# A change to a kernel

A Trainium2 kernel in raw Bass. Each change is traced through the code before it is run; then its result is given, and at the end why.

## The inputs

From the reference program:

~~~python
D_MODEL = 1024
BATCH = 1
SEQ = 256
DEPTH = 2
N_A_LAYERS = DEPTH // 2
N_B_LAYERS = DEPTH - N_A_LAYERS
CONV_WIDTH = 31
FOX_HEADS = 16
FOX_HEAD_DIM = D_MODEL // FOX_HEADS
MEM_LEN = 256
MEM_HEADS = 4
MEM_HEAD_DIM = D_MODEL // MEM_HEADS
D_FF = 4 * D_MODEL
Q_BLOCK = 128
RMS_EPS = 1e-6
LN_EPS = 1e-5
DEPTH_2 = 1
GLA_HEADS = 4
GLA_DK = D_MODEL // 16
GLA_DV = D_MODEL // 8
GLA_LOWRANK = 16
GLA_TAU = 16.0
GLA_CHUNK = 64
MOBA_HEADS = 4
MOBA_DH = 128
MOBA_BLOCK = 256
MOBA_TOPK = 3
MOBA_QCHUNK = 32
NUM_BUCKETS = 32
MAX_DISTANCE = 128
MAX_EXACT = NUM_BUCKETS // 2
D_FF_2 = 2816
FFN_RES = 0.5
EPS = 1e-6
N_MOD = 9
GLA_QK_W = GLA_HEADS * GLA_DK
GLA_V_W = GLA_HEADS * GLA_DV
MOBA_W = MOBA_HEADS * MOBA_DH
IN_SIZES = (GLA_QK_W, GLA_QK_W, GLA_V_W, GLA_LOWRANK, GLA_V_W, MOBA_W, MOBA_W, MOBA_W, D_MODEL, D_MODEL)
IN_WIDTH = sum(IN_SIZES)
_drawn_inputs = setup_inputs
def setup_inputs(seed=0):
    out = dict(first_inputs(seed))
    for name, value in second_inputs(seed + 1).items():
        if name != "x":
            out[name + "_2"] = value
    return out
def setup_inputs(seed=0):
    import zlib
    import numpy as np
    out = dict(_drawn_inputs(seed))
    spreads = {}
    factors = {'norm_mix_g': 2.958,
     'norm_mem_g': 8.0,
     'norm_memsrc_g': 8.0,
     'conv_pw1_b': 7.222,
     'conv_dw_b': 3.766,
     'conv_ln_g': 2.925,
     'conv_ln_b': 8.0,
     'kv_norm_g': 5.936,
     'b_ada_2': 6.522,
     'norm_ff1_2': 7.2,
     'norm_mix_2': 4.668,
     'b_gla_lr_2': 8.0,
     'gla_norm_2': 8.0,
     'rel_bias_2': 4.323,
     'norm_ff2_2': 7.532}
    for name, (base, spread) in spreads.items():
        noise = np.random.default_rng([zlib.crc32(name.encode()), seed]).standard_normal(out[name].shape)
        drawn = base * np.exp(spread * noise) if base else spread * noise
        out[name] = __import__('jax').numpy.asarray(drawn.astype(out[name].dtype))
    for name, factor in factors.items():
        out[name] = (out[name] * factor).astype(out[name].dtype)
    return out
~~~

## The kernel

This version passes the check below. Parts that the changes do not touch are left out, as marked.

~~~python
from contextlib import ExitStack
import numpy as np
import concourse.bass as bass
from concourse import mybir
F32 = mybir.dt.float32
F32R = mybir.dt.float32r
BF16 = mybir.dt.bfloat16
ACT = mybir.ActivationFunctionType
ALU = mybir.AluOpType
AX = mybir.AxisListType
P = 128
D = 1024
T = 256
KT = D // P
PAIRS = KT // 2
TT = T // P
# ... lines 17 to 20 left out
TAPS = 31
# ... lines 22 to 24 left out
G_HEADS = 4
RMS_EPS = 1e-6
LN_EPS = 1e-5
RING = 4
# ... lines 29 to 31 left out
SEGMENT = KT
N_MOD = 9
HALF = D // 2
# ... lines 35 to 41 stand in the diff
    ("pw2_b", KT), ("kv", KT), ("final1", KT), ("ffa", KT), ("mixn", KT), ("ffb", KT),
    ("final2", KT), ("gla", 1), ("ada_b", N_MOD * KT), ("fgate", HEADS),
    ("rms_eps", 1), ("ln_eps", 1), ("eps_sq", 1),
# ... lines 45 to 52 left out
    def __init__(self, name, kind, chunks, elems, per_acc=1):
        self.name, self.kind, self.chunks, self.elems, self.per_acc = name, kind, chunks, elems, per_acc
        self.accs = chunks // per_acc
        self.native = name in NATIVE
def plan():
# ... lines 58 to 76 left out
    begun = {True: 0, False: 0}
# ... lines 78 to 83 left out
        if not s.native and s.name not in RESIDUALS + WHOLE + MEMORY:
# ... lines 85 to 102 left out
STAGE = {s.name: s for s in PLAN}
# ... lines 104 to 117 left out
    return 0 if name in FOLDED and p == LAST else p % 2
def fold_count(name, n):
    return 2 * FOLDED.index(name) + n
# ... lines 121 to 127 stand in the diff
ATTENTIONS = [("mem0", MEM_HEADS, MEM_HEADS), ("fox", HEADS, HEADS // 2), ("mem1", MEM_HEADS, MEM_HEADS),
              ("moba", G_HEADS, G_HEADS)]
ADA_STAGES = [("down0", range(14))] + [
# ... lines 131 to 134 left out
ADA_TILE = {slot: m for m, slot in enumerate(ADA_SLOTS)}
assert len(ADA_SLOTS) == N_MOD * KT
def elems_of(n):
    return next(s.elems for s in PLAN if not s.native and s.base <= n < s.base + s.chunks)
# ... lines 139 to 148 left out
    return sum(STAGE[n].accs for n in names[:names.index(stage)])
# ... lines 150 to 160 left out
def program(nc, dram, out):
    ctx = ExitStack()
    with ctx:
# ... lines 164 to 171 left out
        wsplit = place("wsplit", [P, RING, 2, KT * 256], F32R)
# ... lines 173 to 178 left out
        hA = place("hA", [P, KT, 2 * T], F32R)
# ... lines 180 to 196 left out
        def phased(name, shape, kb, dt=F32):
            return place(name, shape, dt, at=region + int(kb * KB))
# ... lines 199 to 201 left out
        gain_sq = place("gain_sq", [P, KT, P], at=hA_at)
        mem_h = [phased("mem_h0", [P, KT, T], 0), phased("mem_h1", [P, KT, T], 16)]
        mk0 = phased("mk0", [P, KT, T], 24)
        mv0 = phased("mv0", [P, TT, D], 32)
        upad = phased("upad", [P, KT, PAD + T], 40)
        conv = phased("conv", [P, KT, T], 49)
        taps = phased("taps", [P, TAPS, KT], 57)
        mu = phased("mu", [P, T], 58)
        relrep = place("relrep", [BUCKETS + 1, 2, G_HEADS, P], F32R, at=hA_at + 8 * KB)
        onehot = place("onehot", [BUCKETS + 1, SKEW], at=hA_at + 12 * KB)
        onehot_r = place("onehot_r", [BUCKETS + 1, SKEW], F32R, at=hA_at + 14 * KB)
        relT = phased("relT", [BUCKETS + 1, G_HEADS], 57.96875)
# ... lines 214 to 256 left out
        acc = pb("acc", [P, 2, 2, 2 * T])
        score = pb("score", [P, 2, TT, T])
        turned = pb("turned", [P, TT, T])
        stat = pb("stat", [P, 2, T])
        skew_dram = nc.dram_tensor("skew_dram", (G_HEADS, P, SKEW), F32, kind="Internal").ap()
        spill_dram = nc.dram_tensor("spill_dram", (2, KT // 2, P, 2 * T), F32, kind="Internal").ap()
        sems = {}
        def S(name):
            if name not in sems:
                sems[name] = ctx.enter_context(nc.semaphore(name))
# ... lines 267 to 272 stand in the diff
            return mu[:] if name == "mem" else rstd[:]
        raw_loaded = [S(f"raw_loaded{i}") for i in range(RING)]
# ... lines 275 to 278 left out
        def groups(eng, n_chunks, body, unroll=RING, lead=0, tail=0, begun=0):
            first = lead
            last = max(first, (n_chunks - tail) // unroll * unroll)
            if last - first < 2 * unroll:
                first = last = begun
            for c in range(begun, first):
# ... lines 285 to 301 left out
        def _(sp):
            def load_x(p):
                sp.dma_start(x[:, 2 * p:2 * p + 2, :], dram["xT"][:, 2 * p:2 * p + 2, :]).then_inc(x_loaded[p], 16)
            def load_first(p):
                part = slice(2 * p * T, (2 * p + 2) * T)
                sp.dma_start(raw[:, 0, part], dram["pw1"][0, :, part]).then_inc(first_loaded[p], 16)
            def load(st, c, known):
                slot = (st.base + known) % RING
                n = st.ring + known - RING
                if n >= 0:
                    prev = next(s for s in PLAN if s.ring <= n < s.ring + s.chunks)
                    sp.wait_ge(S("native_done" if prev.native else "w_lo"), c + (st.ring - RING - prev.ring + prev.base + 1))
# ... lines 314 to 321 left out
            for c in range(1, RING):
                load(PLAN[0], c, c)
                if c == 1:
                    for tensor, name in ((taps, "taps"), (ident, "ident"), (onehot, "onehot"), (relT, "relT"),
                                         (mask_bf, "mask")):
                        sp.dma_start(tensor[:], dram[name]).then_inc(S("consts_loaded"), 16)
            sp.dma_start(mem_h[1][:], dram["memT"]).then_inc(S("mem_loaded"), 16)
# ... lines 329 to 355 left out
        def _(pe):
            def weights_ready(st, c):
                pe.wait_ge(S("w_hi"), c + (st.base + 1))
                pe.wait_ge(S("w_lo"), c + (st.base + 1))
            def acc_free(st, a, known_a):
                if st.name == "pw2" and known_a < 2:
                    pe.wait_ge(S("memory_kept"), 2 * KT - 1 + known_a)
                elif st.native and st.base + known_a >= KT + 2:
                    pe.wait_ge(S("memory_kept"), a + (st.base - KT - 1))
# ... lines 365 to 373 left out
            def native(name, h, ready=None, after=None, inside={}):
                st = STAGE[name]
                for c in range(st.chunks):
                    n = st.base + c
                    slot, par = n % RING, n % 2
                    if st.ring + c > 0:
                        pe.wait_ge(raw_loaded[slot], 16 * ((st.ring + c) // RING + 1))
                    acc_free(st, c, c)
                    for kt in range(KT):
                        if (c, kt) in inside:
                            inside[c, kt]()
                        if st.ring + c == 0 and kt % 2 == 0:
                            pe.wait_ge(first_loaded[kt // 2], 16)
                        if c == 0 and ready and kt in ready:
                            pe.wait_ge(*ready[kt])
                        for j in range(2):
                            w = raw[:, slot, kt * T:(kt + 1) * T]
                            lhs, rhs = (w[:, j * P:(j + 1) * P], h[:, kt, :])
                            if st.kind == "rows":
                                lhs, rhs = h[:, kt, j * P:(j + 1) * P], w
                            mm = nc.tensor.matmul(acc[:, par, j, 0:T], lhs, rhs, start=kt == 0, stop=kt == KT - 1)
# ... lines 395 to 408 stand in the diff
                            hi, lo = (hA[:, kt, i * T + tt * P:i * T + (tt + 1) * P] for i in range(2))
                            nc.tensor.matmul(dst, hi, w, start=kt == 0, stop=False, skip_group_check=True)
                            nc.tensor.matmul(dst, hi, lo_w, start=False, stop=False, skip_group_check=True)
                            mm = nc.tensor.matmul(dst, lo, w, start=False, stop=kt == KT - 1, skip_group_check=True)
                    mm.then_inc(S("chunk_done"), 1)
            def chunk_cols(st, slot, par, h, kts, cols_of, start, stop, ready):
                for i, kt in enumerate(kts):
# ... lines 416 to 418 left out
                    for j, at in cols_of(i):
                        mm = block_cols(acc[:, par, j, :], wsplit[:, slot, 0, at:at + P],
# ... lines 421 to 423 left out
            def whole_tile(dst, w, lo_w, h, start, stop):
                nc.tensor.matmul(dst, w, h[:, 0, :], start=start, stop=False, skip_group_check=True)
                nc.tensor.matmul(dst, w, h[:, 1, :], start=False, stop=False, skip_group_check=True)
                return nc.tensor.matmul(dst, lo_w, h[:, 0, :], start=False, stop=stop, skip_group_check=True)
# ... lines 428 to 435 left out
            def open_part(name, h, c, p, ready, after=None):
# ... lines 437 to 442 left out
                for kt in (2 * p, 2 * p + 1):
                    for sem, value in ready.get(kt, []):
                        pe.wait_ge(sem, value)
                    for j in range(2):
                        at = kt * 2 * P + j * P
                        dst = open_acc(st, c)[:, j, :]
                        w, lo_w = wsplit[:, slot, 0, at:at + P], wsplit[:, slot, 1, at:at + P]
# ... lines 450 to 454 left out
                if p == PAIRS - 1:
                    mm.then_inc(S("chunk_done"), 1)
                    if after:
                        after(c)
            def linear(name, h, ready, after=None, steps=False, parts=False, begun=()):
# ... lines 460 to 527 left out
                def part(c, p):
# ... lines 529 to 605 left out
            def residual(name, h, ready, norm, parts=(), begun=()):
# ... lines 607 to 609 left out
                def after(c):
# ... lines 611 to 723 left out
            def relative_biases(c):
                if c == 0:
                    pe.wait_ge(S("consts_loaded"), 16 * 5)
# ... lines 727 to 735 left out
            def ln_mean():
                pe.wait_ge(S("rel_copied"), G_HEADS)
                ln_sum(LN_MEAN)
            def ln_sum(folds):
                pe.wait_ge(S("ln_folded"), folds)
                for j in range(2):
                    mm = nc.tensor.matmul(stat[:, 0, :], ones[:], tsum[:, 0, j, :], start=j == 0, stop=j == 1)
# ... lines 743 to 752 stand in the diff
            residual("memo0", hM, memory_tiles(0), "ff0", begun=MEMORY_OPEN.values())
            linear("up0", hA, pair_ready(norm_base("ff0")))
            residual("down0", hid, {2 * c: [(S("up_lo"), c + 1)] for c in range(KF // 2)}, "fox")
            nb = norm_base("fox")
            def fox_chunk(name):
                ready = pair_ready(nb) if name == "k0" else pair_ready(nb + PAIRS) if name == "q0" else None
                return linear(f"fox{name}", hB if name[0] == "q" else hA, ready, steps=True)[1]
            _, fox_gates = linear("foxf", hA, None, steps=True)
# ... lines 761 to 921 left out
            def behind_mixing(stage):
                def after(c):
# ... lines 924 to 969 left out
        def _(act):
            def wait(sem, value):
                act.wait_ge(S(sem), value)
            def split_hi(st, c, known):
                n = st.base + known
                slot = n % RING
                act.wait_ge(raw_loaded[slot], (c - known) * (16 // RING) + 16 * (ring_of(n) // RING + 1))
                if n >= RING:
                    wait("chunk_done", c + (st.base - RING + 1))
                nc.scalar.activation(wsplit[:, slot, 0, 0:elems_of(n)], raw[:, slot, 0:elems_of(n)],
                                     ACT.Copy).then_inc(S("w_hi"), 1)
# ... lines 981 to 1019 left out
            def memory_out(name, dest, after=None):
                st = STAGE[name]
                for c in range(st.chunks):
                    n = st.base + c
                    wait("native_done" if st.native else "chunk_done", n + 1)
                    nc.scalar.activation(dest(c), acc[:, n % 2, :, 0:T], ACT.Copy).then_inc(S("memory_kept"), 1)
                    if after:
                        after(c)
# ... lines 1028 to 1039 left out
            def norm_hi(name, dest, which=0, shift=None, pairs=range(PAIRS)):
                nb = norm_base(name) + PAIRS * which
                for p in pairs:
# ... lines 1043 to 1048 left out
                    for j in range(2):
# ... lines 1050 to 1054 left out
                        last = nc.scalar.activation(dest[:, 2 * p + j, 0:T], tsum[:, p % 2, j, :], ACT.Identity,
                                                    bias=0.0 if shift is None else mod[:, at:at + 1])
# ... lines 1057 to 1125 left out
            def hidden_hi(name, dest):
                def post(c, known):
                    wait(f"{hidden_kind(name)}_r", c + (hidden_base(name) + 1))
                    par = (STAGE[name].acc_base + known) % 2
                    if dest is hid and name.startswith("up"):
                        out_ap = hid[:].rearrange("p (c j) t -> p c j t", j=2)[:, c, :, 0:T]
                        nc.scalar.activation(out_ap, tsum[:, par, :, :], ACT.Copy).then_inc(S(f"{hidden_kind(name)}_hi"), 1)
                    else:
                        nc.scalar.activation(dest[:, c, 0:T], tsum[:, par, 0, :],
                                             ACT.Copy).then_inc(S(f"{hidden_kind(name)}_hi"), 1)
# ... lines 1136 to 1152 left out
            def attention(name, scale, prob, probT, dest, leads=(), between={}):
# ... lines 1154 to 1157 left out
                def exps(h):
# ... lines 1159 to 1161 left out
                    for qt in range(TT):
                        at = 2 * h + qt
                        last = nc.scalar.activation(prob[:, h % 2, qt, :], score[:, h % 2, qt, :], ACT.Exp,
                                                    bias=small[:, 1, at:at + 1], scale=scale,
                                                    accum_out=small[:, 2, at:at + 1])
                    last.then_inc(S("att_exp"), 1)
                def out_hi(g):
                    wait("att_out", b + per_group * (g + 1))
                    nc.scalar.activation(dest(g * tiles, tiles), stat[:, 0:tiles, :], ACT.Copy).then_inc(S("att_hi"), 1)
# ... lines 1171 to 1176 left out
                for h in range(n_heads):
# ... lines 1178 to 1185 left out
                    nc.scalar.activation(dst, src, ACT.Copy).then_inc(S("att_turned"), 1)
# ... lines 1187 to 1196 left out
            def log_sigmoid(z, za_, zl_, sem, first):
# ... lines 1198 to 1200 left out
                nc.scalar.activation(zl_, za_, ACT.Exp, scale=-1.0).then_inc(S(sem + "_ln"), 1)
                wait(sem + "_ln", 2)
                nc.scalar.activation(za_, zl_, ACT.Ln, bias=1.0).then_inc(S(sem + "_ln"), 1)
            act.dma_start(cols[:], dram["cols"]).then_inc(S("cols_loaded"), 16)
# ... lines 1205 to 1209 left out
            wait("cols_loaded", 16)
            nc.scalar.activation(rstd[:, 0:1], col("rms_eps"), ACT.Ln).then_inc(S("log_table"), 1)
            norm_root("mix0")
            def memory_gain(layer, kts):
                for kt in kts:
                    if layer == 0:
                        wait("mem_scaled", kt // 2 + 1)
                    else:
                        wait("mem_h", kt + 1)
                    nc.scalar.activation(mem_h[layer][:, kt, :], mem_h[1][:, kt, :], ACT.Copy,
                                         scale=col(f"src{layer}", kt)).then_inc(S("mem_h"), 1)
            def glu(c):
                wait("acc_summed", c + 1)
                nc.scalar.activation(upad[:, c, PAD:PAD + T], tsum[:, c % 2, 1, :], ACT.Sigmoid,
                                     bias=col("pw1_b", KT + c)).then_inc(S("pw1_sig"), 1)
                if c in (1, 2):
                    for into, p in ((aux[:, 0, :, :], 0), (aux[:, 1, :, :], 1)) if c == 1 else ((lowp[:], 3), (aux[:, 1, :, :], 2)):
# ... lines 1227 to 1229 left out
                        nc.scalar.activation(into, mem_h[1][:, 2 * p:2 * p + 2, :], ACT.Square).then_inc(S("norm_sq"), 1)
                elif c == 4:
                    log_table("mem")
                    norm_root("mem")
                elif c == 5:
                    memory_gain(0, range(KT))
            for c in range(KT):
                glu(c)
            wait("consts_loaded", 16 * 5)
            for h in range(G_HEADS):
                last = nc.scalar.activation(relrep[:, 0, h, :], relT[:, h:h + 1].to_broadcast([BUCKETS + 1, P]), ACT.Copy)
            last.then_inc(S("rel_spread"), 1)
            nc.scalar.activation(onehot_r[:], onehot[:], ACT.Copy).then_inc(S("rel_spread"), 1)
            wait("cond_loaded", 16)
            nc.scalar.activation(ada_w[:].rearrange("p a d -> p (a d)"), cact[:], ACT.Sigmoid).then_inc(S("cond_sig"), 1)
            nc.scalar.activation(ident_bf[:], ident[:], ACT.Copy).then_inc(S("ident_bf"), 1)
            def copy_biases(c):
                row = rel_rows[:, c, :]
                wait("rel_made", c + 1)
                nc.scalar.activation(row, [turned, stat][c % 2][:].rearrange("p a t -> p (a t)"),
                                     ACT.Copy, scale=float(P) ** 0.5).then_inc(S("rel_copied"), 1)
                wait("rel_copied", c + 1)
                act.dma_start(skew_dram[c], row).then_inc(S("skew_stored"), 16)
                if c == 3:
                    memory_gain(1, range(KT))
            def spill_out(which):
                def after(c):
                    i = which * (KT // 2) + c
                    wait("memory_kept", KT + i + 1)
                    act.dma_start(spill_dram[which, c], spill[:, c % 2, :]).then_inc(spilled[c % 2], 16)
                    beside[which, c]()
                return after
# ... lines 1262 to 1268 left out
            def ln_squares(pairs):
                for p in pairs:
                    wait("ln_centred", p + 1)
                    if p >= 2:
                        wait("ln_folded", LN_MEAN + 1)
                    nc.scalar.activation(aux[:, p % 2, :, :], conv[:, 2 * p:2 * p + 2, :],
                                         ACT.Square).then_inc(S("ln_sq"), 1)
# ... lines 1276 to 1279 left out
            def ln_hi(p):
                wait("ln_r", p + 1)
                nc.scalar.activation(hM[:, 2 * p:2 * p + 2, 0:T], tsum[:, p % 2, :, :], ACT.Copy).then_inc(S("ln_hi"), 1)
            def ln_silu(p):
# ... lines 1284 to 1286 left out
                for j in range(2):
                    kt = 2 * p + j
                    nc.scalar.activation(aux[:, p % 2, j, :], conv[:, kt, :], ACT.Sigmoid,
                                         bias=col("ln_b", kt), scale=col("ln_g", kt))
                    last = nc.scalar.activation(tsum[:, p % 2, j, :], conv[:, kt, :], ACT.Identity,
                                                bias=col("ln_b", kt), scale=col("ln_g", kt))
                last.then_inc(S("ln_sig"), 1)
            def value_hi(c):
                split_hi(STAGE["memv1"], c, c)
            def pw2_hi(c):
                split_hi(STAGE["pw2"], c, c)
            def ln_table():
# ... lines 1299 to 1305 stand in the diff
                (1, 0): lambda: (ln_silu(3), ln_hi(2), ln_hi(3), pw2_hi(0)),
                (1, 1): lambda: pw2_hi(1),
                (1, 2): lambda: pw2_hi(2),
# ... lines 1309 to 1319 stand in the diff
                act.wait_ge(spilled[i], 16 * KT // 2)
            residual("pw2", "memq0", [hA])
            memory_attention(0, prob0, probT0, hM)
            residual("memo0", "ff0", [hA])
            feed_forward("up0")
            residual("down0", "fox", [hA])
            norm_hi("fox", hB, 1, pairs=[0, 1])
            s = STAGE["down0"]
            wait("chunk_done", s.base + s.chunks)
# ... lines 1329 to 1344 left out
            def fox_exps(h):
# ... lines 1346 to 1348 left out
                for qt in range(TT):
                    at = 2 * h + qt
                    last = nc.scalar.activation(prob1[:, h % 2, qt, :], score[:, h % 2, qt, :], ACT.Exp,
                                                bias=small[:, 1, at:at + 1], scale=1 / 8,
                                                accum_out=small[:, 2, at:at + 1])
                last.then_inc(S("att_exp"), 1)
            def fox_turned(h):
# ... lines 1356 to 1358 left out
                nc.scalar.activation(probT1[:, h % 2, :, :].rearrange("p a t -> p (a t)")[:, 0:T + P],
                                     turned[:].rearrange("p a t -> p (a t)")[:, 0:T + P],
                                     ACT.Copy).then_inc(S("att_turned"), 1)
# ... lines 1362 to 1364 left out
            for s in range(FOX_PAIRS):
# ... lines 1366 to 1375 left out
                nc.scalar.activation(fo[:, 0, s, :], stat[:, 0, :], ACT.Copy).then_inc(S("att_hi"), 1)
# ... lines 1377 to 1387 left out
            nc.scalar.activation(gain_sq[:], gain_sq[:], ACT.Identity, bias=col("rms_eps")).then_inc(S("gain_sq"), 1)
# ... lines 1389 to 1392 left out
            wait("chunk_done", s.base + s.chunks)
# ... lines 1394 to 1414 left out
            def behind_mixing(stage):
                def post(c, known):
# ... lines 1417 to 1422 left out
                    elif stage == "ingates" and c == VALUES_AT:
                        wait("gla_out", 1)
                        wait("og_silu", 1)
                        nc.scalar.activation(aux[:], score[:], ACT.Square).then_inc(S("gla_sq"), 1)
                        nc.scalar.activation(o_gla[:], score[:].rearrange("p a b t -> p (a b) t"),
                                             ACT.Copy).then_inc(S("gla_kept"), 1)
# ... lines 1429 to 1462 left out
        def _(dve):
            V = nc.vector
            def wait(sem, value):
                dve.wait_ge(S(sem), value)
            AHEAD = RING - 1
            def split_lo(st, c, known):
                n = st.base + known
                slot = n % RING
                wait("w_hi", c + (st.base + 1))
                e = elems_of(n)
                V.tensor_tensor(wsplit[:, slot, 1, 0:e], raw[:, slot, 0:e], wsplit[:, slot, 0, 0:e].bitcast(F32),
                                ALU.subtract).then_inc(S("w_lo"), 1)
            def total(st, a, known_a, dest=None, width=T):
# ... lines 1476 to 1532 left out
            def add_to_x(name, gain=None, bias=None, operand=None):
                st = STAGE[name]
                n = LAST * TILEWISE.index(name) if name not in OPEN else 0
                def add(a, ka, part, scalars, op):
# ... lines 1537 to 1703 left out
            def lo_of(name, dest, pair):
                def lo(c, known):
# ... lines 1706 to 1711 left out
                    else:
                        V.tensor_tensor(dest[:, c, T:2 * T], tsum[:, par, 0, :], dest[:, c, 0:T].bitcast(F32),
                                        ALU.subtract).then_inc(S(f"{hidden_kind(name)}_lo"), 1)
# ... lines 1715 to 1751 left out
            def attention(name, scale, prob, dest, leads=(), between={}):
# ... lines 1753 to 1756 left out
                def largest(h):
                    wait("att_scores", b + h + 1)
                    V.tensor_reduce(small[:, 0, 2 * h:2 * h + 2], score[:, h % 2, :, :], AX.X, ALU.max).then_inc(S("att_max"), 1)
# ... lines 1760 to 1769 left out
                def out_lo(g):
                    wait("att_hi", gb + g + 1)
                    V.tensor_tensor(dest(1, g * tiles, tiles), stat[:, 0:tiles, :],
                                    dest(0, g * tiles, tiles).bitcast(F32), ALU.subtract).then_inc(S("att_lo"), 1)
# ... lines 1774 to 1806 left out
            V.memset(upad[:, :, 0:PAD], 0.0).then_inc(S("pad_ready"), 1)
            wait("cols_loaded", 16)
            for p in range(PAIRS):
                dve.wait_ge(x_loaded[p], 16)
                for j in range(2):
                    kt = 2 * p + j
                    last = V.tensor_scalar(pw1_h[:, kt, :], x[:, kt, :], col("mix0", kt), None, ALU.mult)
                last.then_inc(S("pw1_h"), 1)
            for i, (into, part) in enumerate(((aux[:, 0, :, :], aux[:, 1, :, :]), (tsum[:, 0, :, :], tsum[:, 1, :, :]),
# ... lines 1816 to 1819 left out
                V.tensor_tensor(into, into, part, ALU.add).then_inc(S("input_folded"), 1)
            norm_scale("mix0")
            wait("consts_loaded", 16 * 5)
            taps_done = {kt: 0 for kt in range(KT)}
            latest = {}
# ... lines 1825 to 1831 stand in the diff
                    tap = taps_done[kt]
                    w = taps[:, tap, kt:kt + 1]
# ... lines 1834 to 1843 stand in the diff
                        ins.then_inc(S("conv_tile"), 1)
                    else:
                        ins.then_inc(S("conv_step"), 1)
                        at_step[0] += 1
                        latest[kt] = at_step[0]
            def expand(c):
                wait("native_done", c + 1)
                V.tensor_tensor(tsum[:, c % 2, :, :], acc[:, c % 2, :, 0:T], spread(rstd[:], 2),
# ... lines 1852 to 1855 left out
                V.scalar_tensor_tensor(out=u, in0=tsum[:, c % 2, 0, :], scalar=col("pw1_b", c), in1=u,
                                       op0=ALU.add, op1=ALU.mult).then_inc(S("u_ready"), 1)
                for n in {2: (0,), 3: (1, 2)}.get(c, ()):
# ... lines 1859 to 1861 left out
                    V.tensor_tensor(aux[:, 0, :, :], aux[:, 0, :, :], lowp[:] if n == 1 else aux[:, 1, :, :],
                                    ALU.add).then_inc(S("memory_folded"), 1)
                conv_taps(BESIDE_PW1[c], c + 1)
            wait("pad_ready", 1)
            for c in range(KT):
                expand(c)
                if c == 5:
                    norm_scale("mem")
                    for p in range(PAIRS):
                        m = mem_h[1][:, 2 * p:2 * p + 2, :]
                        V.tensor_tensor(m, m, spread(mu[:], 2), ALU.mult).then_inc(S("mem_scaled"), 1)
            wait("rel_spread", 1)
            V.tensor_tensor(relrep[:, 1, :, :], relT[:].unsqueeze(2).to_broadcast([BUCKETS + 1, G_HEADS, P]),
                            relrep[:, 0, :, :].bitcast(F32), ALU.subtract).then_inc(S("rel_rest"), 1)
            conv_taps(KT * TAPS, KT)
# ... lines 1877 to 1902 stand in the diff
            wait("ln_root", 2)
            wait("ln_centred", PAIRS)
            newton("ln_rstd", 0, var[:], rstd[:], mu[:])
            def ln_lo(p):
                wait("ln_hi", p + 1)
                V.tensor_tensor(hM[:, 2 * p:2 * p + 2, T:2 * T], tsum[:, p % 2, :, :],
                                hM[:, 2 * p:2 * p + 2, 0:T].bitcast(F32), ALU.subtract).then_inc(S("ln_lo"), 1)
            def ln_product(p):
                wait("ln_sig", p + 1)
                V.tensor_tensor(tsum[:, p % 2, :, :], tsum[:, p % 2, :, :], aux[:, p % 2, :, :],
                                ALU.mult).then_inc(S("ln_r"), 1)
# ... lines 1914 to 1923 stand in the diff
            split_lo(STAGE["memv1"], 3, 3)
            ln_product(3)
            ln_lo(2)
            ln_lo(3)
            for c in range(STAGE["pw2"].chunks):
                split_lo(STAGE["pw2"], c, c)
            add_to_x("pw2", bias=lambda kt: col("pw2_b", kt), operand=("memq0", hA, lambda kt: col("memq0", kt)))
# ... lines 1931 to 1952 left out
            V.tensor_tensor(z, z, spread(col("fgate", 0, HEADS), TT), ALU.add).then_inc(S("fgate_z"), 1)
            fox_queries([2, 3])
            wait("fgate_z_ln", 3)
            V.scalar_tensor_tensor(out=small[:, 3, :], in0=small[:, 0, :], scalar=0.0, in1=small[:, 1, :],
                                   op0=ALU.min, op1=ALU.subtract).then_inc(S("logf_ready"), 1)
# ... lines 1958 to 1963 left out
            V.tensor_tensor(negc[0:HEADS, :], turned[0:HEADS, 0, :], negc_part[0:HEADS, 0, :],
                            ALU.subtract).then_inc(S("negc_rest"), 1)
# ... lines 1966 to 1968 left out
            V.tensor_tensor(negc_part[0:HEADS, 2, :], negc[0:HEADS, :], negc_part[0:HEADS, 1, :],
                            ALU.subtract).then_inc(S("negc_ready"), 1)
# ... lines 1971 to 1998 left out
            for s in range(FOX_PAIRS):
# ... lines 2000 to 2014 left out
                V.tensor_tensor(fo[:, 1, s, :], stat[:, 0, :], fo[:, 0, s, :].bitcast(F32),
                                ALU.subtract).then_inc(S("att_lo"), 1)
# ... lines 2017 to 2064 left out
            def behind_incols(c, known):
# ... lines 2066 to 2068 left out
                elif c == 1:
                    wait("lr_z_ln", 3)
                    V.scalar_tensor_tensor(out=loga[:], in0=loga[:], scalar=0.0, in1=za[:],
                                           op0=ALU.min, op1=ALU.subtract).then_inc(S("loga_ready"), 1)
# ... lines 2073 to 2080 left out
            def level_mask(lv):
# ... lines 2082 to 2094 left out
                V.tensor_tensor(A_same[:], A_same[:], product, ALU.add).then_inc(S("gla_masked"), 1)
# ... lines 2096 to 2101 left out
            def gla_variance(c, known):
                if c == ROOT_AT:
                    wait("gla_stat", 1)
                    wait("gla_masked", 2 * NL + 2)
                    for i in range(2):
                        V.tensor_scalar(tsum[:, i, :, :], span_banks[i][:], 1.0 / P, RMS_EPS, ALU.mult,
                                        ALU.add).then_inc(S("gla_var"), 1)
# ... lines 2109 to 2128 left out
            def gla_lo():
                wait("gla_hi", 1)
                V.tensor_tensor(gl[:, :, T:2 * T], o_gla[:], gl[:, :, 0:T].bitcast(F32), ALU.subtract).then_inc(S("gla_lo"), 1)
# ... lines 2132 to 2140 left out
            for c in range(KT):
                par = (st.acc_base + c) % 2
                t = tsum[:, par, :, :]
                wait("chunk_done", st.base + c + 1)
# ... lines 2145 to 2147 left out
                V.tensor_tensor(t, acc[:, par, :, 0:T], gates[:, c, :, :], ALU.mult).then_inc(S("acc_summed"), 1)
                wait("acc_summed", st.acc_base + c + 1)
                V.tensor_tensor(t[:, 0, :], t[:, 0, :], t[:, 1, :], ALU.add).then_inc(S("branch_r"), 1)
# ... lines 2151 to 2166 left out
            for p in range(PAIRS):
                wait("norm_sq", PAIRS * q + p + 1)
                for kt in (2 * p, 2 * p + 1):
                    last = V.tensor_scalar(x[:, kt, :], x[:, kt, :], col("final2", kt), None, ALU.mult)
# ... lines 2171 to 2175 left out
                V.tensor_tensor(pair, pair, spread(rstd[:], 2), ALU.mult).then_inc(S("final_ready"), 1)
        @block.gpsimd
        def _(pool):
# ... lines 2179 to 2184 stand in the diff
            for i in range(NL + 1):
                wait("gla_exp", i + 1)
                if i:
                    wait("gla_scores", i)
                G.tensor_tensor(qe[:], inT[:, 0:2, :], decay[:], ALU.mult).then_inc(S("gla_qk"), 1)
                G.tensor_tensor(ke[:], inT[:, 2:4, :], decay[:], ALU.mult).then_inc(S("gla_qk"), 1)
# ... lines 2191 to 2197 left out
    before = (i[:, None] <= i[None, :]).astype(np.float32)
# ... lines 2199 to 2304 left out
~~~

## The check

Each version is built for the chip and then run in the instruction-level simulator with its race detector on. The run must end, and the outputs must be finite and agree with the reference within bounds. A version can fail by a data race, a semaphore race, a deadlock, NaN or inf, wrong values, a read of memory that it has not written, or a refusal by the build. The simulator fills memory that was never written with NaN and refuses most reads of bytes that still belong to an earlier tile. The race detector takes semaphore waits and drains, with what follows from them, as order. Queue order serves between TensorE's matmuls and transposes, except in the row-tile case below; on another engine it does not order a compute instruction's write after an earlier compute instruction's read, whatever the distance. It also counts as data races, when nothing orders them, two engines on one PSUM bank and 32-partition quadrant, reads included; two matmuls from different row tiles of one tiling mode into one bank and quadrant; and two Pool instructions in which different Q7 cores both read or both write the same 16 partitions, the cores being counted from each operand's start partition. A wait on an engine's compute instruction covers its earlier compute instructions. Most reads of SBUF or PSUM bytes last written under another tensor's name are refused, padding included.

## Change 1, to the kernel above

~~~diff
--- before.py
+++ after.py
@@ -35,7 +35,7 @@
 SKEW = 512
 BUCKETS = 32
 MEMORY = ["memk0", "memv0", "memk1", "memv1"]
-NATIVE = ["pw1", "memk0", "memv0", "memk1"]
+NATIVE = ["pw1", "memk0", "memv0"]
 COLUMNS = [
     ("mix0", KT), ("mix1", KT), ("memq0", KT), ("memq1", KT), ("src0", KT), ("src1", KT),
     ("ff0", KT), ("ff1", KT), ("pw1_b", 2 * KT), ("dw_b", KT), ("ln_g", KT), ("ln_b", KT),
@@ -121,7 +121,9 @@
 def stat_count(q):
     return sum(1 if n in ("mix0", "mem") else 2 if n in FOLDED else PAIRS for n, _ in NORMS[:q])
 LN_TABLE = 3
-BESIDE_PW1 = [13, 12, 11, 11, 11, 2, 12, 0]
+BESIDE_PW1 = [13, 14, 11, 14, 11, 6, 12, 0]
+CONV_POOL = [1, 3, 5]
+CONV_OWN = [kt for kt in range(KT) if kt not in CONV_POOL]
 LN_MEAN, LN_SQUARES = 3, 6
 BESIDE_SQUARES = {"fox": 5, "ffa": 0, "mixn": 3, "ffb": 0, "final2": 5}
 SINGLE = ["fox", "ffa", "mixn", "ffb"]
@@ -267,6 +269,9 @@
             return sems[name]
         def col(name, i=0, n=1):
             return cols[:, COL[name] + i:COL[name] + i + n]
+        def conv_acc(kt):
+            i = CONV_OWN.index(kt) % 4
+            return score[:, i // 2, i % 2, :]
         def open_acc(st, c):
             return acc[:, (st.acc_base + c // 2) % 2, c % 2, :].rearrange("p (j t) -> p j t", j=2)
         def root_of(name):
@@ -395,14 +400,27 @@
                     mm.then_inc(S("native_done"), 1)
                     if after:
                         after(c)
-            def split_values():
-                st = STAGE["memv1"]
+            def split_keys(name, inside={}):
+                st = STAGE[name]
                 for c in range(st.chunks):
                     weights_ready(st, c)
-                    pe.wait_ge(S("memory_kept"), 3 * (KT // 2) + c - 1)
+                    pe.wait_ge(S("memory_kept"), MEMORY.index(name) * (KT // 2) + c - 1)
                     for kt in range(KT):
+                        if (c, kt) in inside:
+                            inside[c, kt]()
                         if c == 0:
                             pe.wait_ge(S("mem_lo"), kt // 2 + 1)
+                        for j in range(2):
+                            w, lo_w = (wsplit[:, c, i, kt * T + j * P:kt * T + (j + 1) * P] for i in range(2))
+                            mm = whole_tile(acc[:, c % 2, j, 0:T], w, lo_w, hA[:, kt, :].rearrange("p (s t) -> p s t", s=2),
+                                            kt == 0, kt == KT - 1)
+                    mm.then_inc(S("chunk_done"), 1)
+            def split_values(name):
+                st = STAGE[name]
+                for c in range(st.chunks):
+                    weights_ready(st, c)
+                    pe.wait_ge(S("memory_kept"), MEMORY.index(name) * (KT // 2) + c - 1)
+                    for kt in range(KT):
                         w, lo_w = (wsplit[:, c, i, kt * T:(kt + 1) * T] for i in range(2))
                         for tt in range(TT):
                             dst = acc[:, c % 2, tt, 0:T]
@@ -743,10 +761,8 @@
                 mm.then_inc(S("ln_stat"), 1)
             native("memk0", mem_h[0], {kt: (S("mem_h"), kt + 1) for kt in range(KT)}, after=relative_biases)
             native("memv0", mem_h[0])
-            native("memk1", mem_h[1], {kt: (S("mem_h"), KT + kt + 1) for kt in range(KT)},
-                   after=None,
-                   inside={(1, 5): ln_mean, (2, 6): lambda: ln_sum(LN_SQUARES)})
-            split_values()
+            split_keys("memk1", {(0, 1): ln_mean, (1, 5): lambda: ln_sum(LN_SQUARES)})
+            split_values("memv1")
             residual("pw2", hM, {2 * p: [(S("ln_lo"), p + 1)] for p in range(PAIRS)}, "memq0")
             memory_attention(0, hA, mq0, mk0, lambda kt, at, n: mv0[:, kt, at:at + n], prob0, probT0,
                              (S("memory_kept"), 2 * KT), hM)
@@ -1299,7 +1315,7 @@
                 nc.scalar.preload_act_table_set("natural_log_exp_and_others")
                 nc.scalar.activation(rstd[:, 0:1], col("ln_eps"), ACT.Ln).then_inc(S("log_table"), 1)
             beside = {
-                (0, 0): lambda: (ln_table(), ln_squares(range(PAIRS)), value_hi(0)),
+                (0, 0): lambda: value_hi(0),
                 (0, 1): lambda: (ln_root(), value_hi(1)),
                 (0, 2): lambda: (ln_silu(0), ln_silu(1), ln_hi(0), value_hi(2)),
                 (0, 3): lambda: (ln_silu(2), ln_hi(1), value_hi(3)),
@@ -1309,11 +1325,19 @@
                 (1, 3): lambda: pw2_hi(3),
             }
             memory_out("memk0", lambda c: mk0[:, 2 * c:2 * c + 2, :], copy_biases)
-            memory_out("memv0", lambda c: mv0[:, :, c * T:(c + 1) * T])
-            wait("skew_stored", 16 * G_HEADS)
-            for p in range(PAIRS):
-                nc.scalar.activation(hA[:, 2 * p:2 * p + 2, 0:T], mem_h[1][:, 2 * p:2 * p + 2, :],
-                                     ACT.Copy).then_inc(S("mem_hi"), 1)
+            def memory_operand():
+                wait("skew_stored", 16 * G_HEADS)
+                for p in range(PAIRS):
+                    nc.scalar.activation(hA[:, 2 * p:2 * p + 2, 0:T], mem_h[1][:, 2 * p:2 * p + 2, :],
+                                         ACT.Copy).then_inc(S("mem_hi"), 1)
+            def key_hi(c):
+                if c == 0:
+                    memory_operand()
+                if c == 3:
+                    ln_table()
+                    ln_squares(range(PAIRS))
+                split_hi(STAGE["memk1"], c, c)
+            memory_out("memv0", lambda c: mv0[:, :, c * T:(c + 1) * T], key_hi)
             memory_out("memk1", spill_at(0), spill_out(0))
             memory_out("memv1", spill_at(1), spill_out(1))
             for i in range(2):
@@ -1825,7 +1849,7 @@
             at_step = [0]
             def conv_taps(n, made):
                 for i in range(n):
-                    begun = [kt for kt in range(made) if taps_done[kt] < TAPS][:2]
+                    begun = [kt for kt in CONV_OWN if kt < made and taps_done[kt] < TAPS][:2]
                     if not begun:
                         return
                     kt = begun[i % len(begun)]
@@ -1834,10 +1858,13 @@
                     u = upad[:, kt, tap:tap + T]
                     if tap == 0:
                         wait("u_ready", kt + 1)
-                        ins = V.tensor_scalar(conv[:, kt, :], u, w, col("dw_b", kt), ALU.mult, ALU.add)
+                        if CONV_OWN.index(kt) >= 4:
+                            wait("conv_tile", CONV_OWN.index(kt) - 3)
+                        ins = V.tensor_scalar(conv_acc(kt), u, w, col("dw_b", kt), ALU.mult, ALU.add)
                     else:
                         wait("conv_step", latest[kt])
-                        ins = V.scalar_tensor_tensor(out=conv[:, kt, :], in0=u, scalar=w, in1=conv[:, kt, :],
+                        out_ap = conv[:, kt, :] if tap == TAPS - 1 else conv_acc(kt)
+                        ins = V.scalar_tensor_tensor(out=out_ap, in0=u, scalar=w, in1=conv_acc(kt),
                                                      op0=ALU.mult, op1=ALU.add)
                     taps_done[kt] = tap + 1
                     if tap == TAPS - 1:
@@ -1877,26 +1904,30 @@
             def ln_fold(into, first, second, done):
                 V.tensor_tensor(tsum[:, into, :, :], first, second, ALU.add).then_inc(S("ln_folded"), 1)
                 wait("ln_folded", done)
-            wait("conv_tile", KT)
+            wait("conv_tile", len(CONV_OWN))
+            wait("conv_pool", len(CONV_POOL) * TAPS)
             ln_fold(0, conv[:, 0:2, :], conv[:, 2:4, :], 1)
             ln_fold(1, conv[:, 4:6, :], conv[:, 6:8, :], 2)
             ln_fold(0, tsum[:, 0, :, :], tsum[:, 1, :, :], LN_MEAN)
+            for p in range(PAIRS):
+                wait("mem_hi", p + 1)
+                V.tensor_tensor(hA[:, 2 * p:2 * p + 2, T:2 * T], mem_h[1][:, 2 * p:2 * p + 2, :],
+                                hA[:, 2 * p:2 * p + 2, 0:T].bitcast(F32), ALU.subtract).then_inc(S("mem_lo"), 1)
+            split_lo(STAGE["memk1"], 0, 0)
+            split_lo(STAGE["memk1"], 1, 1)
             wait("ln_stat", 1)
             V.tensor_scalar(mu[:], stat[:, 0, :], 1.0 / D, None, ALU.mult).then_inc(S("ln_mean"), 1)
             wait("ln_mean", 1)
             for p in range(PAIRS):
                 c2 = conv[:, 2 * p:2 * p + 2, :]
                 V.tensor_tensor(c2, c2, spread(mu[:], 2), ALU.subtract).then_inc(S("ln_centred"), 1)
-            for p in range(PAIRS):
-                wait("mem_hi", p + 1)
-                V.tensor_tensor(hA[:, 2 * p:2 * p + 2, T:2 * T], mem_h[1][:, 2 * p:2 * p + 2, :],
-                                hA[:, 2 * p:2 * p + 2, 0:T].bitcast(F32), ALU.subtract).then_inc(S("mem_lo"), 1)
+            split_lo(STAGE["memk1"], 2, 2)
             wait("ln_sq", 2)
             ln_fold(0, aux[:, 0, :, :], aux[:, 1, :, :], LN_MEAN + 1)
             wait("ln_sq", PAIRS)
             ln_fold(1, aux[:, 0, :, :], aux[:, 1, :, :], LN_MEAN + 2)
             ln_fold(0, tsum[:, 0, :, :], tsum[:, 1, :, :], LN_SQUARES)
-            split_lo(STAGE["memv1"], 0, 0)
+            split_lo(STAGE["memk1"], 3, 3)
             wait("ln_root", 1)
             V.tensor_scalar(var[:], stat[:, 0, :], 1.0 / D, LN_EPS, ALU.mult, ALU.add).then_inc(S("ln_var"), 1)
             wait("ln_var", 1)
@@ -1914,10 +1945,11 @@
             for p in range(PAIRS):
                 c2 = conv[:, 2 * p:2 * p + 2, :]
                 V.tensor_tensor(c2, c2, spread(rstd[:], 2), ALU.mult).then_inc(S("ln_y"), 1)
-            split_lo(STAGE["memv1"], 1, 1)
+            split_lo(STAGE["memv1"], 0, 0)
             ln_product(0)
             ln_product(1)
             ln_lo(0)
+            split_lo(STAGE["memv1"], 1, 1)
             split_lo(STAGE["memv1"], 2, 2)
             ln_product(2)
             ln_lo(1)
@@ -2179,6 +2211,19 @@
             G = nc.gpsimd
             def wait(sem, value):
                 pool.wait_ge(S(sem), value)
+            wait("pad_ready", 1)
+            wait("consts_loaded", 16 * 5)
+            wait("cols_loaded", 16)
+            for i, kt in enumerate(CONV_POOL):
+                wait("u_ready", kt + 1)
+                for tap in range(TAPS):
+                    w, u = taps[:, tap, kt:kt + 1], upad[:, kt, tap:tap + T]
+                    if tap == 0:
+                        G.tensor_scalar(conv[:, kt, :], u, w, col("dw_b", kt), ALU.mult, ALU.add).then_inc(S("conv_pool"), 1)
+                    else:
+                        wait("conv_pool", i * TAPS + tap)
+                        G.scalar_tensor_tensor(out=conv[:, kt, :], in0=u, scalar=w, in1=conv[:, kt, :],
+                                               op0=ALU.mult, op1=ALU.add).then_inc(S("conv_pool"), 1)
             wait("norm_lo", norm_base("fox") + PAIRS)
             G.memset(negc_row[:], 0.0).then_inc(S("negc_zeroed"), 1)
             wait("acc_summed", STAGE["incols"].acc_base + 3)
~~~

### Trace

1. The diff in order:
   - `NATIVE` loses memk1, so memk1 takes the split path (`wsplit`, `w_hi`, `w_lo`, `chunk_done`).
   - `BESIDE_PW1` changes. `CONV_POOL` = [1,3,5], so `CONV_OWN` = [0,2,4,6,7]. `conv_acc` is put in PSUM `score`.
   - PE gains `split_keys`, with `ln_mean` and `ln_sum` moved inside it. The native memk1 call goes, and its `mem_h` waits go with it.
   - ACT: `beside` (0,0) shrinks. `memory_operand` and `key_hi` run as the hook of memv0's `memory_out`.
   - DVE: taps accumulate in PSUM. `mem_lo` and the `split_lo` calls move.
   - Pool runs three conv tiles and increments `conv_pool`.

2. Ring and counts. The native chunks are pw1 0–7, memk0 8–11 and memv0 12–15. memk1 now has base 0 and ring 16, memv1 base 4, pw2 base 8. SP's load of memk1 chunk c waits `native_done` c + (16-4-12+12+1) = c+13, which is memv0 chunk c. memv1's load waits `w_lo` c+1. Slots are 0..3 for both, as `wsplit[:, c, ...]` expects. `split_hi` for n=4..7 waits `chunk_done` 1..4, so PE has left the slot. The ring counts close.

3. Are the `acc` banks free? `split_keys` waits `memory_kept` 2*4+c-1 = 7, 8, 9, 10. Value 7 is memv0 chunk 2 (n=14, parity 0), 8 is chunk 3 (parity 1), and 9 is memk1 chunk 0. memv1 waits 11..14. `memory_out` reads `acc[:, n % 2]` with n=c after `chunk_done` c+1. Each wait names the previous reader of that parity.

4. Operands of `whole_tile`: `hA[:, kt, :]` seen as [P,2,256] gives hi at index 0 and lo at index 1, which is the layout that ACT and DVE write. PE waits `mem_lo` kt//2+1 in chunk 0, which covers all of hA for later chunks and for memv1. The three products restore nearly full precision.

5. DVE conv. Slots are kt0→0, kt2→1, kt4→2, kt6→3, kt7→0. kt7's first tap waits `conv_tile` 4-3 = 1, which is kt0's last tap, the last reader of slot 0. `score` is 4 KiB, two banks, with no other engine on it in the printed lines of this span. Each instruction has at most one PSUM input and writes fp32, as the Trainium skill's PSUM page requires.

6. Pool. `pad_ready`, `consts_loaded`, `cols_loaded` and `u_ready` kt+1 cover its inputs. Tap t of tile i waits i*31+t; the last wait is 92. DVE waits 93 before the folds. The operands are SBUF only. Whether Pool accepts `scalar_tensor_tensor` the Trainium skill does not say.

7. Can the new order deadlock? ACT's `key_hi(0)` gives `mem_hi` 4 and `w_hi` 1; `key_hi(1)` and `key_hi(2)` give 2 and 3. DVE does its folds, `mem_lo`, and `split_lo` 0 and 1. PE at (0,1) gives `ln_stat` 1. DVE centres and does `split_lo` 2 (`w_hi` 3). ACT in `key_hi(3)` squares, with p≥2 waiting `ln_folded` 4, which DVE gives after `ln_sq` 2. DVE then folds to 6, and `split_lo` 3 meets `w_hi` 4. PE at (1,5) needs `ln_folded` 6 and `memory_kept` 8, the latter given before `key_hi(3)`. Then (0,0) gives `w_hi` 5 and (0,1) gives 6. DVE's memv1 `split_lo` 0, products 0 and 1, `ln_lo(0)` and `split_lo` 1 follow. `split_lo` 2 waits 7, given after `ln_hi(0)`. No cycle is found.

8. Statistic bank: `ln_mean` waits `rel_copied` 4, so ACT has left `stat`. `ln_sum` at (1,5) waits `ln_folded` 6, which covers DVE's read of the mean. No two engines meet there.

9. What orders ACT's read of `mem_h[1]` after its own in-place gain? `copy_biases(3)` runs `memory_gain(1, range(KT))`, raising `mem_h` to 9..16. Inside it, `wait("mem_h", kt + 1)` reaches only 8, the layer 0 copies. Next comes memv0 chunk 0: wait `native_done` 13, copy (`memory_kept` 5), then `key_hi(0)`. `memory_operand` waits `skew_stored` 64 and reads `mem_h[1][:, 2 * p:2 * p + 2, :]`.

10. Do those waits carry the gain? The last skew DMA is issued in `copy_biases(3)` before the gain, so `skew_stored` does not. `native_done` 13 follows PE's `acc_free` wait, `memory_kept` 0+12-8-1 = 3, which is memk0 chunk 2, before the gain. Nothing ACT awaits comes from after the gain. DVE's `mem_lo` is not at fault, since `mem_hi` covers ACT's earlier instructions.

11. Did the old place have an order? There the copies followed all four memv0 copies. `native_done` 16 required `memory_kept` 6, memv0 chunk 1's copy on ACT, issued after the gain. A wait on it covers the earlier gain, so PE's round trip ordered the old read. Moving the block to the chunk 0 hook loses exactly that path. Between gain kt=7 and the p=3 read stand four ACT instructions: the chunk 0 copy and p=0..2.

12. Does the ACT queue close it? The check takes semaphore waits and drains as order and gives queue order to TensorE. The Trainium skill's VectorE page warns that the same-engine drain does not make a read after a write safe, and includes a ScalarE accumulator output read stale by the next op. It also reports that one intervening DVE op removed staleness. That is a measurement and leaves some doubt about a distant pair.

13. Weighing: ring, banks, conv and the semaphore chain close. The unclosed access is ACT's `mem_hi` copy reading `mem_h[1]` after the unawaited gain, on every schedule. The forecast is a data race there, with a pass possible if the detector accepts a read after a write at that distance.

Verdict before the run: it fails with a data race (chance of passing: 45 in 100).

### Result

The version was refused by the build.

~~~text
ValueError: I-14740: Engine Pool is invalid for TensorScalarPtr instruction. Must be DVE. A scalar_tensor_tensor runs only on the Vector engine (DVE), and the compiler refuses the program. Use nc.vector.scalar_tensor_tensor
  line 2346, in kernel: program(nc, dram, out)
  line 2209, in program: @block.gpsimd
  line 2225, in _: G.scalar_tensor_tensor(out=conv[:, kt, :], in0=u, scalar=w, in1=conv[:, kt, :],
~~~

## Trying a fix

The build refuses the `G.scalar_tensor_tensor` line of the new Pool loop: engine Pool is invalid for a TensorScalarPtr of that form, which only DVE runs. Step 6 left exactly this open. Tap 0 of kt 1, a `G.tensor_scalar`, got past; tap 1 was refused. A repair that keeps the taps on Pool needs the multiply and the add as two Pool instructions, and a place for the product. `conv[:, 7, :]` serves: DVE now writes it only at kt 7's last tap, which must then wait for Pool. A tile has 1 + 2*30 = 61 increments, three tiles 183, so the counts change. The second fault is steps 9 to 11: `memory_operand` reads `mem_h[1]` with no wait on the layer 1 gain; `mem_h` 16 supplies it.

~~~diff
--- before.py
+++ after.py
@@ -1328,4 +1328,5 @@
             def memory_operand():
                 wait("skew_stored", 16 * G_HEADS)
+                wait("mem_h", 2 * KT)
                 for p in range(PAIRS):
                     nc.scalar.activation(hA[:, 2 * p:2 * p + 2, 0:T], mem_h[1][:, 2 * p:2 * p + 2, :],
@@ -1864,4 +1865,6 @@
                     else:
                         wait("conv_step", latest[kt])
+                        if kt == CONV_OWN[-1] and tap == TAPS - 1:
+                            wait("conv_pool", len(CONV_POOL) * (2 * TAPS - 1))
                         out_ap = conv[:, kt, :] if tap == TAPS - 1 else conv_acc(kt)
                         ins = V.scalar_tensor_tensor(out=out_ap, in0=u, scalar=w, in1=conv_acc(kt),
@@ -1906,5 +1909,5 @@
                 wait("ln_folded", done)
             wait("conv_tile", len(CONV_OWN))
-            wait("conv_pool", len(CONV_POOL) * TAPS)
+            wait("conv_pool", len(CONV_POOL) * (2 * TAPS - 1))
             ln_fold(0, conv[:, 0:2, :], conv[:, 2:4, :], 1)
             ln_fold(1, conv[:, 4:6, :], conv[:, 6:8, :], 2)
@@ -2222,7 +2225,10 @@
                         G.tensor_scalar(conv[:, kt, :], u, w, col("dw_b", kt), ALU.mult, ALU.add).then_inc(S("conv_pool"), 1)
                     else:
-                        wait("conv_pool", i * TAPS + tap)
-                        G.scalar_tensor_tensor(out=conv[:, kt, :], in0=u, scalar=w, in1=conv[:, kt, :],
-                                               op0=ALU.mult, op1=ALU.add).then_inc(S("conv_pool"), 1)
+                        done = i * (2 * TAPS - 1) + 2 * tap
+                        product = conv[:, CONV_OWN[-1], :]
+                        wait("conv_pool", done - 1)
+                        G.tensor_scalar(product, u, w, None, ALU.mult).then_inc(S("conv_pool"), 1)
+                        wait("conv_pool", done)
+                        G.tensor_tensor(conv[:, kt, :], conv[:, kt, :], product, ALU.add).then_inc(S("conv_pool"), 1)
             wait("norm_lo", norm_base("fox") + PAIRS)
             G.memset(negc_row[:], 0.0).then_inc(S("negc_zeroed"), 1)
~~~

Pool keeps only `tensor_scalar` and `tensor_tensor`, and every product and sum waits for the one before. Pool needs only `u_ready` 2, 4 and 6 from DVE, all given before kt 7's last tap, so the wait for 183 closes no cycle. The `mem_h` wait counts increments already issued on ACT. What remains is an early use of the bytes of `conv[:, 7, :]` or of `wsplit` in left-out lines, or another fault behind the build refusal. Chance of passing: 77 in 100.

The patched version passed the check.

The run confirms that the Pool split passes the check; no chip ran it. The patch cures the refusal: Pool keeps only `tensor_scalar` and `tensor_tensor`. Each product waits for the previous add, since all share one buffer, and kt 7's last tap waits for Pool. The `mem_h` wait was not tested alone, so that race is unproven. "only at kt 7's last tap" is false: the `ln_centred` and `ln_y` lines also write `conv`, later. "only `u_ready`" omits DVE's `pad_ready`, given earlier.

## Why change 1 failed

The build's message gives the rule that decides the case: a `scalar_tensor_tensor` belongs to the Vector engine. Before the change every tap was issued through `V`, and the printed Pool block began at `wait("norm_lo", norm_base("fox") + PAIRS)`, so no convolution work stood there. The build stopped at that line, so the simulator and its race detector never ran on this version.

On a chip. The build refuses this version, so no program exists and nothing reaches a chip.

The trace in hindsight. Step 6 stood on the faulty line, left the question of Pool and `scalar_tensor_tensor` open and moved on. Step 13 dropped it and forecast a race. The printed code showed the operation only as `V.scalar_tensor_tensor` before this change, so its first move to `G` needed weighing, and a refusal comes before any race.

The race of steps 9 to 13 was never put to the detector. Their counts hold: inside the layer 1 gain `mem_h` is awaited only to 8, and the old path ran through `native_done` 16 and `memory_kept` 6. The patched version awaits `mem_h` 16 before the copies, so it lacks that unawaited read. Whether the detector would have objected is not shown.

The recounts in steps 2 and 3 agree with the code.

To carry over. When a change moves an operation to another engine, settle first whether that engine accepts that very operation: here `scalar_tensor_tensor` was refused on Pool. If that stays open, rank a build refusal ahead of any race, because it is met first.
